# A change to a kernel

A Trainium2 kernel in raw Bass. Each change is traced through the code before it is run; then its result is given, and at the end why.

## The inputs

From the reference program:

~~~python
D_MODEL = 2048
BATCH = 1
SEQ = 256
DEPTH = 1
HEAD_DIM = 128
N_HEADS_SB = (D_MODEL // HEAD_DIM) // 2
N_HEADS_DSA = (D_MODEL // HEAD_DIM) - N_HEADS_SB
SB_WIDTH = N_HEADS_SB * HEAD_DIM
DSA_WIDTH = N_HEADS_DSA * HEAD_DIM
IDX_HEADS = 16
IDX_DIM = 64
TOPK_MAX = 256
ROPE_THETA = 500000.0
ROPE_FRACTION = 4
D_FF = 5504
CONV_WIDTH = 3
Q_BLOCK = 128
EPS = 1e-6
NEG_BIG = -1e30
COL_SIZES = (
    SB_WIDTH, SB_WIDTH, SB_WIDTH,
    DSA_WIDTH, HEAD_DIM, HEAD_DIM,
    IDX_HEADS * IDX_DIM, IDX_DIM,
    IDX_HEADS,
)
IN_COLS = sum(COL_SIZES)
SPLIT_POINTS = tuple(int(v) for v in np.cumsum(COL_SIZES)[:-1])
_first_inputs = first_inputs
_narrow_inputs = first_inputs
DEPTH_2 = 2
CHUNK = 64
A_HEADS = 6
A_DIM = A_HEADS * HEAD_DIM
B_HEADS = 6
B_Q_LORA = 512
B_KV_LORA = 256
B_NOPE = 128
B_ROPE = 64
B_V = 128
B_DIM = B_HEADS * B_V
ROPE_THETA_2 = 10000.0
C_HEADS = 4
C_QK = 64
C_V = 2 * C_QK
C_DIM = C_HEADS * C_V
REL_BUCKETS = 32
REL_MAX_DIST = 128
def setup_inputs(seed=0):
    out = dict(first_inputs(seed))
    for name, value in second_inputs(seed + 1).items():
        if name != "x":
            out[name + "_2"] = value
    return out
def setup_inputs(seed=0):
    import zlib
    import numpy as np
    out = dict(_drawn_inputs(seed))
    spreads = {}
    factors = {'norm_g_2': 8.0,
     'b_forget_2': 4.833,
     'mla_q_norm_g_2': 8.0,
     'w_uq_2': 4.701,
     'mla_kv_norm_g_2': 8.0,
     'w_ukv_2': 3.452,
     'lambda_q1_2': 8.0,
     'lambda_k1_2': 8.0,
     'lambda_q2_2': 64.0,
     'lambda_k2_2': 64.0,
     'diff_subln_g_2': 8.0,
     'rel_bias_2': 2.907,
     'final_norm_g_2': 8.795}
    for name, (base, spread) in spreads.items():
        noise = np.random.default_rng([zlib.crc32(name.encode()), seed]).standard_normal(out[name].shape)
        drawn = base * np.exp(spread * noise) if base else spread * noise
        out[name] = __import__('jax').numpy.asarray(drawn.astype(out[name].dtype))
    for name, factor in factors.items():
        out[name] = (out[name] * factor).astype(out[name].dtype)
    return out
~~~

## The kernel

This version passes the check below. Parts that the changes do not touch are left out, as marked.

~~~python
from contextlib import ExitStack
import numpy as np
import concourse.bass as bass
from concourse import mybir
F32 = mybir.dt.float32
F32R = mybir.dt.float32r
I32 = mybir.dt.int32
ALU = mybir.AluOpType
ACT = mybir.ActivationFunctionType
AX = mybir.AxisListType
P = 128
T = 256
D = 2048
KT = D // P
HD = 128
EPS = 1e-6
# ... lines 17 to 20 left out
QSB, KSB, VSB, QDS, KDS, VDS, QIX, KIX, WIX = 0, 1024, 2048, 3072, 4096, 4224, 4352, 5376, 5440
# ... lines 22 to 68 left out
def build_program(nc, x, c, positions, w_ada, b_ada, norm1_g, w_in, sb_norm_g, dsa_norm_g, w_out, norm2_g,
# ... lines 70 to 76 left out
    with ctx:
        def sb(name, cols, dt=F32):
            return ctx.enter_context(nc.sbuf_tensor(name, [P, cols], dt))
        X = sb("X", 2 * D)
# ... lines 81 to 83 left out
        with nc.sbuf_tensor("BELOW", [P, LATENT[0]], F32), nc.sbuf_tensor("LATHI", [P, 1536], F32R) as LATHI, \
                nc.sbuf_tensor("BETWEEN", [P, LATENT[1] - LATENT[0] - 1536], F32), \
                nc.sbuf_tensor("LATLO", [P, 1536], F32R) as LATLO:
            pass
        BIG = sb("BIG", 2 * W2)
# ... lines 89 to 91 left out
        WK = sb("WK", 3072)
        KX = sb("KX", 256)
        CST = sb("CST", C_W)
        PV = sb("PV", V_W)
        MODC = sb("MODC", 96)
        BADA = sb("BADA", 96)
        SM = sb("SM", 388)
        PS = ctx.enter_context(nc.psum_tensor("PS", [P, 8, 512], F32))
        sems = {}
        def S(name):
            if name not in sems:
                sems[name] = ctx.enter_context(nc.semaphore(name))
            return sems[name]
# ... lines 105 to 114 left out
        Xv = X[:, :].rearrange("p (h d) -> p h d", h=2)
        XN = BIG[:, 0:2 * D].rearrange("p (h d) -> p h d", h=2)
# ... lines 117 to 126 left out
        ST = SM[:, 128:160]
        WCOL = SM[:, 160:176]
        NMX, SUMS, RINV = SM[:, 176:180], SM[:, 180:184], SM[:, 184:188]
# ... lines 130 to 133 left out
        STT_ = SM[:, 228:236]
        TR0 = SM[:, 236:384]
        OSC, R1 = SM[:, 384:386], SM[:, 386:388]
        CB = AD[:, 0:1024].rearrange("p (a k) -> p a k", a=4)
        QN = AD[:, 1024:2560].rearrange("p (i h x) -> p i h x", i=6, h=2)
        QR = AD[:, 2560:3328].rearrange("p (h w) -> p h w", h=2)
# ... lines 140 to 230 left out
        def keep_busy(pe, bank, n):
            for _ in range(n):
                pe.matmul(PS[:, bank, :], ident, CST[:, 0:512], start=True, stop=True)
# ... lines 234 to 236 left out
        def hi(act, gs, reg, per_slot, j, size):
# ... lines 238 to 242 left out
            act.activation(WHI[:, (q % HL) * GR:(q % HL) * GR + size], r, ACT.Copy).then_inc(S("hi_done"), 1)
# ... lines 244 to 276 left out
        def ada_load(sp, u, kt):
# ... lines 278 to 282 left out
            if ada_head(u):
                src = wada_v[:, kt, 0:4096].rearrange("p (v n) -> p v n", v=2)[:, :, 512 * u:512 * u + 512]
                dst = ada_slot(u, kt).rearrange("p (v n) -> p v n", v=2)
            else:
                dst = ada_slot(u, kt)
                src = wada_v[:, kt, u * 1024:u * 1024 + 1024] if isinstance(u, int) else \
                    wada_v[:, kt, bass.ds(u * 1024, 1024)]
            sp.dma_start(dst, src).then_inc(head_in[t % 12] if ada_head(u) else ada_in[kt % 4], 16)
# ... lines 291 to 316 left out
        def ada_reduce(pe, u, bank=7):
# ... lines 318 to 324 left out
        def ada_sum_out(dve, u, bank=7):
            dve.wait_ge(S("ada_sum"), u - 3)
            dve.tensor_copy(ada_acc(u)[:, 0:T], PS[:, bank, 0:T]).then_inc(S("ada_sum_out"), 1)
        def ada_sum_turn(pe, u, bank=7):
            pe.wait_ge(S("ada_sum_out"), u - 3)
# ... lines 330 to 355 left out
        def ada_out(dve, u, bank=7):
            dve.wait_ge(S("ada_red"), u + 1)
            if ada_head(u):
                src = PS[:, 7, T:2 * T].rearrange("p (i v j z) -> p v j i z", i=2, v=2, j=2)
                for v in range(2):
                    mod, b = (t[:, 16 * v + 4 * u:16 * v + 4 * u + 4].rearrange("p (j i) -> p j i", i=2) for t in (MODC, BADA))
                    op = dve.tensor_tensor(mod, src[:, v, :, :, 0], b, ALU.add)
            else:
                src = PS[:, bank, T:2 * T].rearrange("p (i j z) -> p j i z", i=2, j=4)
                mod, b = (t[:, 8 * u:8 * u + 8].rearrange("p (j i) -> p j i", i=2) for t in (MODC, BADA))
                op = dve.tensor_tensor(mod, src[:, :, :, 0], b, ALU.add)
# ... lines 367 to 374 left out
        def chunk_sp(sp, ph, it, par, n=None, ada=None):
            n = n or ph.n
            for s in range(ph.spc):
# ... lines 378 to 380 left out
                src = ph.w[s * 4 * P:s * 4 * P + rows, :].rearrange("(k p) n -> p k n", p=P)
                rs, sem = raw_slot(gs), raw_in[gs % RAW]
                if not ph.gates:
                    cs = it * (2 * ph.n) + par * ph.n
                    sl = slice(cs, cs + n) if isinstance(cs, int) else bass.ds(cs, n)
                    dst = rs[:, 0:(rows // P) * n].rearrange("p (k n) -> p k n", n=n)
                    sp.dma_start(dst, src[:, :, sl]).then_inc(sem, 16)
                else:
                    dst = rs[:, 0:4 * n].rearrange("p (k v n) -> p k v n", v=2, n=n // 2)
                    for v in range(2):
                        cs = it * ph.n + (par * (ph.n // 2) + v * DFF)
                        sl = slice(cs, cs + n // 2) if isinstance(cs, int) else bass.ds(cs, n // 2)
                        sp.dma_start(dst[:, :, v, :], src[:, :, sl]).then_inc(sem, 16)
                if ada is not None:
# ... lines 395 to 403 left out
        def chunk_dve(dve, ph, it, par, n=None, before=None, ada=None):
            for s in range(ph.spc):
# ... lines 406 to 410 left out
                if ada is not None:
                    for kt in ada_kts(ada[1], par * 4 + s):
                        ada_mac(dve, ada[0], kt)
                    if par == 1 and ada[1] == 3 and s == 2:
                        ada_sum_out(dve, ada[0])
                    if par == 1 and ada[1] == 3 and s == 3:
                        ada_out(dve, ada[0])
        def before_of(it, par):
# ... lines 419 to 425 stand in the diff
            kn, o = min(4, pc.kts), 0
            src = pc.w[s * 4 * P:(s * 4 + kn) * P, :].rearrange("(k p) n -> p k n", p=P)
            dst = raw_slot(gs)[:, 0:kn * pc.n].rearrange("p (k n) -> p k n", n=pc.n)
            for c0, n in pc.cols:
                sp.dma_start(dst[:, :, o:o + n], src[:, :, c0:c0 + n]).then_inc(raw_in[gs % RAW], 16)
# ... lines 431 to 438 left out
        def head_pe(pe, q):
            c, s = HEAD[q // 2]
            gi, n = 2 * s + q % 2, 496
            pe.wait_ge(S("h_lo"), gi + 1)
# ... lines 443 to 450 left out
        def first_out(act, pc, count):
            act.wait_ge(S("mm_done"), count)
            for m in range(2):
                bank, o = PS[:, 2 * (pc.cn % 2 if pc.cn > 2 else pc.cn) + m, :], 0
                for i, (c0, n) in enumerate(pc.cols):
                    if pc.tt:
                        op = act.activation(tiles(B1, c0 + 2 * m * P, P, 2),
                                            bank.rearrange("p (j h x) -> p j h x", j=2, h=2), ACT.Copy)
                    else:
                        op = act.activation(B1[:, m, c0:c0 + n], bank[:, o:o + n], ACT.Copy)
# ... lines 461 to 471 left out
        def loads_out(i):
            at = [3] * 4 + [min(t + 7, 31) for t in MAC_OUT[:-4]]
            return [IN_MACS + k for k, t in enumerate(at) if t == i]
        def head_mac(dve, q):
            for m, t in enumerate(MAC_AT):
# ... lines 477 to 499 left out
        LATH, LATL = (t[:, :].rearrange("p (k t) -> p k t", t=T) for t in (LATHI, LATLO))
# ... lines 501 to 515 left out
        def piece_pe(pe, pc, after, stat=None):
            b, n = pc.cn % 2, pc.n
            hh, hl = (LATH, LATL) if pc.kts < 16 else (HHv, HLv)
            for gi in range(2 * pc.spc):
# ... lines 520 to 523 left out
                if stat is not None:
                    pe.wait_ge(S("h_lo"), stat + (pc.kt0 + gi * pc.kg) // 2 + 1)
                parts = []
                for k in range(pc.kg):
                    kt, o = pc.kt0 + gi * pc.kg + k, (q % HL) * GR + k * n
                    for t in range(pc.tt):
                        w = slice(o + t * P, o + (t + 1) * P)
# ... lines 531 to 540 left out
        def piece_out(eng, who, pc):
# ... lines 542 to 548 left out
            for m in range(2) if both else (0,) if who == "act" else (1,):
                src, dst = bank_out(pc, m)
# ... lines 551 to 555 left out
                elif pc.kind == "gate":
                    eng.activation(dst, src, ACT.Silu, scale=OSC[:, m:m + 1]).then_inc(done, 1)
                elif who == "act":
                    eng.activation(dst, src, ACT.Copy, scale=OSC[:, m:m + 1] if pc.kind == "x" else 1.0).then_inc(done, 1)
                elif pc.kind == "x":
                    eng.tensor_scalar(dst, src, OSC[:, m:m + 1], None, ALU.mult).then_inc(done, 1)
                else:
                    eng.tensor_copy(dst, src).then_inc(done, 1)
# ... lines 564 to 566 left out
        def bank_out(pc, m):
# ... lines 568 to 577 left out
            dst = (QR if pc.kind == "q" else B2)[:, :, pc.rest:pc.rest + n]
# ... lines 579 to 589 left out
        def block2_input(eng, who, l, first=None, second=None, beside=None, stat=None, lat_stat=None):
# ... lines 591 to 620 left out
        def out2_start(eng, who, l, tally, chain=None):
            g0 = place[f"w_out_2{l}"][0]
            st0 = tally.at("st")
            def split(i):
                if who == "act":
# ... lines 626 to 628 left out
                    eng.activation(HHR[:, i, :], merged2(i), ACT.Copy).then_inc(S("st_hi"), 1)
# ... lines 630 to 648 left out
        def half_load(sp, gs, j, src):
            if j == 0:
                ge(sp, S("lo_done"), 2 * (gs - 3))
            sp.dma_start(raw_slot(gs)[:, j * GR:(j + 1) * GR], src).then_inc(raw_in[gs % RAW], 16)
        def down_load(sp, i):
            half_load(sp, place["w_down"][0] + i // 2, i % 2, w_down[0][i * P:(i + 1) * P, 0:GR])
        def kout(eng, who, name, w, kts, src, tally, macs=None, wait=None, beside=None, second=None,
# ... lines 656 to 664 left out
            for i in range(2 * kts):
# ... lines 666 to 674 left out
                elif who == "act":
                    if split and i not in split_ahead:
# ... lines 677 to 679 left out
                        eng.activation(sth[:, r, :], src(kt), ACT.Copy).then_inc(S("st_hi"), 1)
                    if i not in ahead:
                        weight_hi(i)
                elif who == "dve":
                    if split and i not in split_ahead:
# ... lines 685 to 687 left out
                        eng.tensor_tensor(stl[:, r, :], src(kt), sth[:, r, :].bitcast(F32), ALU.subtract)\
# ... lines 689 to 714 left out
                if macs:
# ... lines 716 to 718 left out
                    elif who == "dve":
                        for k, t in enumerate(macs):
# ... lines 721 to 739 left out
        def last_two(pe, q, parts):
            def terms(k, t, last):
# ... lines 742 to 744 left out
                return pe.matmul(o, lh, wl, start=False, stop=last)
# ... lines 746 to 756 left out
        def last_four(pe, q, parts, rows):
# ... lines 758 to 770 left out
            for t in (1, 3):
                for k in range(4):
                    mm = terms(k, t)
                    if t == 3:
                        mm.then_inc(S("mm_done"), 1)
# ... lines 776 to 782 stand in the diff
                    eng.wait_ge(S("tile_done"), tally.add("td"))
                else:
                    eng.wait_ge(S("mm_done"), q_end)
            for t in range(4):
                i, n2, h = 4 * c + t, t // 2, t % 2
                col = c * 1024 + n2 * 512
                xs = Xv[:, h, col:col + 512]
                ps = PS[:, 4 * c + t, :]
                k = tally.add("add")
                if not gated:
                    if who == "dve":
                        product_done(t)
                        eng.tensor_tensor(xs, ps, xs, ALU.add).then_inc(S("x_add"), 1)
                    continue
                tmp = WK[:, (i % 4) * 512:(i % 4 + 1) * 512]
                g = tally.add("gated")
                own = own_last and t == 3
                if who == "dve":
                    if between and t == 2:
                        between(eng)
                    product_done(t)
                    if i >= 4:
                        eng.wait_ge(S("x_add"), k - 4)
                    eng.wait_ge(S("gr_row"), rows)
# ... lines 807 to 820 stand in the diff
            for step in range(3):
                chain(dve.tensor_tensor(t, y, y, ALU.mult))
                chain(dve.scalar_tensor_tensor(t, t, -0.5, ms, ALU.mult, ALU.mult))
                if step < 2:
                    chain(dve.scalar_tensor_tensor(y, t, 1.5, y, ALU.add, ALU.mult))
            dve.scalar_tensor_tensor(r, t, 1.5, y, ALU.add, ALU.mult).then_inc(S("rm_r"), 1)
        def rms(eng, who, parts, widths, tally, chain=None):
            n = len(parts)
            sq = tally.add("rm_sq", n)
            k = tally.add("rm")
            s, ms, y, r, t = ST[:, 0:n], ST[:, 8:8 + n], ST[:, 16:16 + n], ST[:, 24:24 + n], STT_[:, 0:n]
            if who == "act":
                for i, (src, junk) in enumerate(parts):
                    eng.activation(junk, src, ACT.Square, accum_out=ST[:, i:i + 1]).then_inc(S("rm_sq"), 1)
            elif who == "dve":
                eng.wait_ge(S("rm_sq"), sq)
                i = 0
                while i < n:
                    j = i
                    while j < n and widths[j] == widths[i]:
                        j += 1
                    op = eng.tensor_scalar(ms[:, i:j], s[:, i:j], 1.0 / widths[i], EPS, ALU.mult, ALU.add)
                    i = j
                chain(op)
# ... lines 845 to 852 stand in the diff
                               accum_out=ST[:, 2 * n + h:2 * n + h + 1]).then_inc(S("rm_sq"), 1)
        def xn_junk(n, h):
            return XN[:, h, n * 512:(n + 1) * 512]
        def b1_junk(n, h):
            return B1[:, h, QSB + n * 512:QSB + (n + 1) * 512]
        def rms_x(eng, who, x0, tally, chain=None):
            sq = tally.add("rm_sq", 8)
# ... lines 860 to 871 stand in the diff
        FG = WK[:, 0:D]
        def last_x(h, n):
            return Xv[:, h, n * 512:(n + 1) * 512]
        def final_gain(dve, h, n, sq, tally):
            dve.wait_ge(S("rm_sq"), sq)
            tally.add("x_g")
            dve.tensor_tensor(last_x(h, n), last_x(h, n), FG[:, n * 512:(n + 1) * 512], ALU.mult).then_inc(S("x_g"), 1)
        def final_tail(eng, who, tally, chain=None):
            td, sq, rm, x0 = tally.at("td"), tally.at("rm_sq"), tally.at("rm"), 28
            q_end = 2 * place["w_out_21"][0] + 32
            def square(h, n, k):
                eng.wait_ge(S("x_add"), x0 + k)
                eng.activation(xn_junk(n, h), last_x(h, n), ACT.Square, accum_out=ST[:, 2 * n + h:2 * n + h + 1])\
                   .then_inc(S("rm_sq"), 1)
            def add(h, n):
                eng.tensor_tensor(last_x(h, n), PS[:, 2 * n + h, :], last_x(h, n), ALU.add).then_inc(S("x_add"), 1)
            def root(h):
                col = lambda c: ST[:, c + h:c + h + 1]
                total, ms, half, y, t = col(10), col(12), col(14), col(16), col(18)
                chain(eng.scalar_tensor_tensor(total, col(8), col(4), col(6), ALU.add, ALU.add))
                eng.tensor_scalar(half, total, -0.5 / D, -0.5 * EPS, ALU.mult, ALU.add)
                chain(eng.tensor_scalar(ms, total, 1.0 / D, EPS, ALU.mult, ALU.add))
                chain(eng.tensor_scalar(y.bitcast(I32), ms.bitcast(I32), -0.5, RSQRT_SEED, ALU.mult, ALU.add))
# ... lines 895 to 900 left out
            def scaled_gain(h, n):
                eng.scalar_tensor_tensor(last_x(h, n), last_x(h, n), ST[:, 24 + h:25 + h], FG[:, n * 512:(n + 1) * 512],
                                         ALU.mult, ALU.mult).then_inc(S("y_dve"), 1)
            def scaled(h, a, b):
                eng.activation(Xv[:, h, a:b], Xv[:, h, a:b], ACT.Copy, scale=ST[:, 24 + h:25 + h])\
                   .then_inc(S("y_act"), 1)
            if who == "dve":
                chain(eng.tensor_tensor(ST[:, 8:10], ST[:, 0:2], ST[:, 2:4], ALU.add))
# ... lines 909 to 913 left out
                eng.wait_ge(S("rm_sq"), sq + 2)
# ... lines 915 to 921 left out
                eng.wait_ge(S("rm_sq"), sq + 4)
                root(1)
                scaled_gain(1, 3)
                eng.tensor_scalar(last_x(1, 2), last_x(1, 2), ST[:, 25:26], None, ALU.mult).then_inc(S("y_dve"), 1)
# ... lines 926 to 936 left out
        def prep_norm(eng, who, tally, chain=None, x0=None, before_scale=None):
            if x0 is None:
                k = rms(eng, who, [(Xv[:, h, :], XN[:, h, :]) for h in range(2)], [D, D], tally, chain)
            else:
                k = rms_x(eng, who, x0, tally, chain)
            tally.add("xn", 2)
            if before_scale:
# ... lines 944 to 954 stand in the diff
        def prep_w_in(who, tally):
            def go(eng, kp):
                if who == "pe":
                    if kp < 7:
                        ge(eng, S("h_dve"), kp)
                    else:
                        eng.wait_ge(S("ada_out"), 4)
                turn_split(eng, who, kp, tally, lambda j, h: XN[:, h, (2 * kp + j) * P:(2 * kp + j + 1) * P],
                           lambda kt: SCOL[:, kt:kt + 1], lambda kt: MODC[:, kt:kt + 1], 6 if kp < 7 else 7)
# ... lines 964 to 970 stand in the diff
            x0 = 8 + 8 * l
            def go(eng, kp):
                if who == "pe":
                    eng.wait_ge(S("x_add"), x0 + 2 * (kp // 2 + 1))
# ... lines 975 to 978 left out
                turn_split(eng, who, kp, tally, lambda j, h: Xv[:, h, (2 * kp + j) * P:(2 * kp + j + 1) * P],
                           scale, None, X_BANKS[kp], TAIL[:, 0:1024])
# ... lines 981 to 990 left out
        def late_x(who, prep, add=None):
            at = {"pe": {1: (4,), 2: (5, 6), 3: (7,)}, "dve": {3: (4,), 4: (5,), 5: (6,), 6: (7,)},
                  "act": {4: (4,), 5: (5,), 6: (6,), 7: (7,)}}[who]
            hooks = {gi: (lambda e, kps=kps: [prep(e, kp) for kp in kps]) for gi, kps in at.items()}
# ... lines 995 to 1001 stand in the diff
            if who == "pe":
                if bank is None:
                    ge(eng, S("h_dve"), t0 - 3)
# ... lines 1005 to 1024 stand in the diff
                eng.wait_ge(S("h_act"), t0 + 1)
                eng.tensor_tensor(hl, f, hh.bitcast(F32), ALU.subtract).then_inc(S("h_lo"), 1)
        def input_norm(who, l, tally, chain=None):
            def stats(eng):
                if who == "act" and l == 0:
                    eng.wait_ge(S("x_add"), 16)
                if who == "act" and l == 1:
                    eng.wait_ge(S("x_add"), 24)
                rms(eng, who, [(Xv[:, h, :], XN[:, h, :]) for h in range(2)], [D, D], tally, chain)
                if who == "dve":
                    chain(eng.tensor_copy(R1, ST[:, 24:26]))
            def final_norm(eng, h):
                eng.wait_ge(S("fin_in"), 16)
                eng.scalar_tensor_tensor(Xv[:, h, :], Xv[:, h, :], R1[:, h:h + 1], AD[:, 1024:1024 + D],
                                         ALU.mult, ALU.mult).then_inc(S("x_fin"), 1)
            def again(eng):
                if who == "act":
                    eng.wait_ge(S("x_fin"), 2)
                rms(eng, who, [(Xv[:, h, :], XN[:, h, :]) for h in range(2)], [D, D], tally, chain)
            def signal_scale(eng):
                op = eng.tensor_tensor(OSC, R1, ST[:, 24:26], ALU.mult) if l == 0 else eng.tensor_copy(OSC, R1)
# ... lines 1046 to 1074 left out
        def turn(eng, who, jobs, tally, bank=None):
            for src, dst, nj, scale in jobs:
                m = tally.at("tr")
                tally.add("tr")
                b = 4 + m % 4 if bank is None else bank
                mine = who == ("act" if m % 2 == 0 else "dve")
                if who == "pe":
                    if bank is None:
# ... lines 1083 to 1086 left out
                    for j in range(nj):
                        for h in range(2):
                            mm = eng.transpose(PS[:, b, (2 * j + h) * P:(2 * j + h + 1) * P], src(j, h), ident)
                    mm.then_inc(S("tr_full"), 1)
                elif mine:
                    eng.wait_ge(S("tr_full"), m + 1)
                    pb = PS[:, b, 0:nj * T].rearrange("p (j h x) -> p j h x", j=nj, h=2)
                    if scale is None:
                        if who == "act":
                            op = eng.activation(dst, pb, ACT.Copy)
                        else:
                            op = eng.tensor_copy(dst, pb)
                    else:
                        for j in range(nj):
                            if who == "act":
                                op = eng.activation(dst[:, j], pb[:, j], ACT.Copy, scale=scale[j])
                            else:
                                op = eng.tensor_scalar(dst[:, j], pb[:, j], scale[j], None, ALU.mult)
# ... lines 1105 to 1118 left out
        def softmax_steps(eng, who, jobs, tally, chain=None, banks=None):
# ... lines 1120 to 1173 left out
            def dve_logits(i):
# ... lines 1175 to 1179 left out
                for hf in range(2):
                    eng.tensor_tensor_reduce(blk(LG[b], hf), blk(scores(job, m), hf), job["mask"](hf, b),
                                             -job["scale"], 3e38, ALU.add, ALU.min,
                                             NMX[:, 2 * b + hf:2 * b + hf + 1]).then_inc(S("sm_lg"), 1)
            def act_exp(i):
# ... lines 1185 to 1188 left out
                for hf in range(2):
                    eng.wait_ge(S("sm_lg"), 2 * m + hf + 1)
                    eng.activation(blk(PR[b], hf), blk(LG[b], hf), ACT.Exp, bias=NMX[:, 2 * b + hf:2 * b + hf + 1],
                                   scale=-1.0, accum_out=SUMS[:, 2 * b + hf:2 * b + hf + 1]).then_inc(S("sm_p"), 1)
            def act_pt(i):
# ... lines 1194 to 1199 left out
                eng.activation(PT[u % 2], bank(1)[:, 0:384], ACT.Copy).then_inc(S("sm_pt_out"), 1)
# ... lines 1201 to 1237 left out
        def rope(eng, chain, view, start, heads, pitch, off, half, cos, sin, tmp):
# ... lines 1239 to 1242 left out
            t = [tmp[:, i * n:(i + 1) * n].rearrange("p (h a x) -> p h a x", h=2, a=heads) for i in range(4)]
# ... lines 1244 to 1261 left out
        def up_pe(pe, it, par, nt, stat=None, after=None, ada=None):
            cn = it * 2 + par
            for s in range(up.spc):
                gs, reg = slot_of(up, it, par, s)
                for j in range(2):
# ... lines 1267 to 1274 stand in the diff
                    pe.wait_ge(S("hi_done"), reg * 2 + (q + 1))
# ... lines 1276 to 1281 stand in the diff
                    if hi_first:
                        pe.wait_ge(S("h_lo"), stat + 1)
                        for k, t in tiles_:
                            pe.matmul(ffn_tile(par, t), WHI[:, wt[k, t]], HLv[:, k, :], start=False, stop=False)
# ... lines 1286 to 1293 left out
                    if ada is not None and par == 1 and ada[1] == 3 and gi == 3:
                        ada_reduce(pe, ada[0])
                    if ada is not None and par == 1 and ada[1] == 3 and gi == 5:
# ... lines 1297 to 1300 left out
        def ffn_act_tap2(act, it, par, nt):
# ... lines 1302 to 1305 left out
            for t in range(2 * nt):
                op = act.activation(T1[:, t, :], ffn_tile(par, t), ACT.Identity, scale=ffn_w(3, t, nt),
                                    bias=ffn_w(0, t, nt))
# ... lines 1309 to 1324 left out
        def ffn_dve_gate(dve, cn, nt):
            n = nt * T
            dve.wait_ge(S("ff_silu"), cn + 1)
            o = slice(cn * 2 * T, cn * 2 * T + n) if isinstance(cn, int) else bass.ds(cn * (2 * T), n)
            dve.tensor_tensor(BIG[:, o], WK[:, n:2 * n], EG[:, 0:n], ALU.mult).then_inc(S("ff_out"), 1)
        def ffn_pool_taps(pool, cn, nt):
            f = slice(2 * cn, 2 * cn + nt) if isinstance(cn, int) else bass.ds(cn * 2, nt)
# ... lines 1332 to 1338 left out
        def gate_row_out(eng, who, z):
# ... lines 1340 to 1344 left out
            elif who == "act":
                eng.wait_ge(S("gr_turn"), z + 1)
                eng.activation(GTMP, PS[0:KT, 7 - z, 0:P], ACT.Copy).then_inc(S("gr_tmp"), 1)
# ... lines 1348 to 1351 left out
        def gate_row_in(sp, z, c, dst):
            row = gate_dram[z].ap().rearrange("(c k) p -> c (k p)", c=2)[c:c + 1, :]
            sp.dma_start(dst, row.broadcast_to((P, 1024))).then_inc(S("gr_row"), 16)
# ... lines 1355 to 1359 left out
        def run_up(eng, who, prep, stat=None, tally=None):
            def pair(it, pars, ada=None, stat=None, gate=False):
                for par in pars:
# ... lines 1363 to 1365 left out
                    pit, ppar = before_of(it, par)
                    pc = None if first else (it * 2 + (par - 1))
                    if who == "sp":
                        chunk_sp(eng, up, it, par, n, ada)
# ... lines 1370 to 1376 stand in the diff
                              first_hooks(who, prep, 4) if first else {0: lambda e: gate_row_out(e, who, 1)} if gate and par else None,
                              ada)
                        if isinstance(it, int) and 1 <= cn <= 3:
                            idle_turns(eng, 6)
# ... lines 1381 to 1386 left out
                            prep(eng, kp)
                    elif who == "act":
                        chunk_act(eng, up, it, par, n, {
                            4: lambda e: (gate_row_out(e, who, 1) if gate and par else None,
# ... lines 1391 to 1396 stand in the diff
                           .then_inc(S("h_lo"), 1)
                        up_lo(eng, 1)
                        for q in range(2, 8):
                            prep(eng, q)
# ... lines 1401 to 1406 left out
                    elif who == "pool" and first:
                        tally.add("ts")
                        eng.wait_ge(S("h_lo"), stat + 1)
# ... lines 1410 to 1413 left out
            pair(0, (0, 1), stat=stat)
# ... lines 1415 to 1435 left out
        HF, LF = SPARE[:, 0:2 * D], SPARE[:, 2 * D:4 * D]
# ... lines 1437 to 1498 left out
        def sb_exp_act(act, hp):
# ... lines 1500 to 1502 left out
            act.activation(SBE[hp], SBE[hp], ACT.Exp, scale=-1.0).then_inc(S("sb_exp"), 1)
        def sb_ln_act(act, hp):
            act.wait_ge(S("sb_exp"), hp + 1)
            act.activation(SBE[hp], SBE[hp], ACT.Ln, bias=1.0).then_inc(S("sb_l"), 1)
# ... lines 1507 to 1525 left out
        def ds_norm(eng, who, tally, chain=None):
# ... lines 1527 to 1555 left out
        SC = TAIL1[:, 2150:2534]
        MD, SCW = WK[:, 2304:2688], WK[:, 2688:3072]
# ... lines 1558 to 1572 left out
        def ix_act(act, gi):
            act.wait_ge(S("ix_mm"), gi + 1)
            ge(act, S("ix_used"), gi - 1)
            act.activation(RL[:, gi % 2, :].rearrange("p (a n) -> p a n", a=2), PS[:, 4:6, :], ACT.Relu,
                           scale=1.0 / 32).then_inc(S("ix_relu"), 1)
# ... lines 1578 to 1597 left out
        def topk_step(dve, chain, k):
# ... lines 1599 to 1603 left out
            elif k <= TOPK // 8:
                src = SC if k == 1 else SCW
# ... lines 1606 to 1632 left out
        def turn1(eng, who, k):
            src, dst, nj = turn_jobs1()[k]
# ... lines 1635 to 1665 left out
        def block1_beside(eng, who, tally, chain=None):
# ... lines 1667 to 1722 left out
        def norm_turn(eng, who, k):
# ... lines 1724 to 1729 left out
            elif who == ("act" if k % 2 == 0 else "dve"):
                eng.wait_ge(S("m1_full"), k + 1)
                pb = PS[:, 4 + k, :].rearrange("p (j h x) -> p j h x", j=2, h=2)
                for j in range(2):
                    dst, sc = tiles(B1, KSB + 2 * k * P, P, 2)[:, j], PV[:, V_SB + 2 * k + j:V_SB + 2 * k + j + 1]
# ... lines 1735 to 1753 left out
        def stick_breaking_rest(eng, who, tally, chain=None):
# ... lines 1755 to 1874 left out
        def forget_step(eng, who, l):
# ... lines 1876 to 1881 left out
            def act_ln():
# ... lines 1883 to 1885 left out
                eng.activation(fa, fa, ACT.Exp, scale=-1.0).then_inc(S("fx_steps"), 1)
                eng.wait_ge(S("fx_steps"), 2 * l + 2)
                eng.activation(fa, fa, ACT.Ln, bias=1.0).then_inc(S("fx_ln"), 1)
# ... lines 1889 to 1905 left out
            def act_rows():
                eng.wait_ge(S("cum_turn"), l + 1)
                eng.activation(CTMP, PS[0:12, 6, P:T], ACT.Copy).then_inc(S("cum_tmp"), 1)
# ... lines 1909 to 1917 left out
        def block2_beside(eng, who, l, tally, chain=None):
# ... lines 1919 to 1984 left out
        def block2_tail(eng, who, l, tally, chain=None):
# ... lines 1986 to 2009 left out
        def latent_split(eng, who, l, kp, tally):
# ... lines 2011 to 2013 left out
            turn_split(eng, who, kp, tally, lambda j, h: b2(h, col(2 * kp + j)), sc, None,
                       dst=tuple(t[:, kp * 512:(kp + 1) * 512] for t in (LATHI, LATLO)))
        def latent_norm(eng, part, l, tally, chain=None):
# ... lines 2017 to 2035 left out
        def diff_stats(eng, who, l, tally, chain=None):
# ... lines 2037 to 2052 left out
        def _(sp):
            ty = Tally()
            sp.dma_start(TR0[:, 0:16], c.rearrange("a (p k) -> p (a k)", p=P)).then_inc(S("c_in"), 16)
            for u in range(4):
                for kt in range(KT):
                    ada_load(sp, u, kt)
                    if u == 0 and kt in (1, 4):
                        h = kt // 4
                        sp.dma_start(Xv[:, h, :], x[0, h * P:(h + 1) * P, :]).then_inc(S("x_in"), 16)
# ... lines 2062 to 2101 left out
            for h, o, by_act, by_dve in ((0, 0, 1, 0), (0, 1024, 2, 1), (1, 1024, 2, 3), (1, 0, 3, 3)):
                sp.wait_ge(S("y_act"), by_act)
                ge(sp, S("y_dve"), by_dve)
                sp.dma_start(out[0, h * P:(h + 1) * P, o:o + 1024], Xv[:, h, o:o + 1024]).then_inc(S("y_out"), 16)
            sp.wait_ge(S("y_out"), 64)
        @block.scalar
        def _(act):
# ... lines 2109 to 2111 left out
            act.activation(TR0[:, 32:48], TR0[:, 0:16], ACT.Exp, scale=-1.0).then_inc(S("c_exp"), 1)
# ... lines 2113 to 2170 left out
            for l in range(2):
# ... lines 2172 to 2176 left out
                kout(act, "act", f"w_out_2{l}", w_out_2[l], 16, merged2, ty, beside=early_x("act", 1, prep, None) if l == 0
                     else lambda e, kt: (rms_x_squares(e, 24, 0, xn_junk), ty.add("rm_sq", 4)) if kt == 8 else None,
# ... lines 2179 to 2183 left out
        def _(dve):
# ... lines 2185 to 2272 left out
            def add_out(e, kt):
                if kt == 1:
                    kout_add(e, "dve", "w_out", 16, 0, ty, True, GROW1, 32)
                if kt == 6:
                    ada_sum_out(e, 8, 1)
                if kt == 8:
                    ada_out(e, 8, 1)
# ... lines 2280 to 2286 stand in the diff
               .then_inc(S("scol"), 1)
            dve.wait_ge(S("scol"), 5)
            dve.wait_ge(S("x_add"), 8)
            prep_norm(dve, "dve", ty, chain, x0=0)
            run_up(dve, "dve", prep_turn("dve", lambda kt: SCOL[:, kt:kt + 1], lambda kt: MODC[:, 48 + kt:49 + kt], ty),
                   stat=ty.at("ts"))
# ... lines 2293 to 2297 left out
            def gains(i):
                if i == 0:
                    dve.wait_ge(S("fin_in"), 32)
                final_gain(dve, i % 2, i // 2, ty.add("rm_sq"), ty)
# ... lines 2302 to 2313 left out
        def _(pool):
# ... lines 2315 to 2320 left out
            for z in range(2):
                kout_add(pool, "pool", "w_out", 16, z, ty, True, own_last=z == 1)
            run_up(pool, "pool", prep, stat=ty.at("ts"), tally=ty)
# ... lines 2324 to 2345 left out
        def _(pe):
# ... lines 2347 to 2350 left out
            rows = BIG[:, 2 * D:2 * D + 6 * P].rearrange("p (t x) -> p t x", t=6)
# ... lines 2352 to 2356 left out
            normed(pe, 2)
# ... lines 2358 to 2396 left out
                    ada_reduce(e, 8, 1)
                if kt == 6:
                    ada_sum_turn(e, 8, 1)
            kout(pe, "pe", "w_out", w_out[0], 16, None, ty, beside=reduce_8, order=W_OUT_ORDER,
# ... lines 2401 to 2407 stand in the diff
            run_up(pe, "pe", prep_turn("pe", None, None, ty), stat=ty.at("ts"))
            keep_busy(pe, 7, 5)
            pe.wait_ge(S("ff_conv"), UPN)
            stat = ty.at("ts")
            prep = prep_x("pe", 0, None, ty)
            kout(pe, "pe", "w_down", w_down[0], FT, None, ty, beside=early_x("pe", 0, prep, None))
            for l in range(2):
                base = ty.at("ts") + 4
                block2_input(pe, "pe", l, first=late_x("pe", prep), second=input_norm("pe", l, ty),
                             beside=block2_beside(pe, "pe", l, ty), stat=stat, lat_stat=lambda base=base: base)
                stat = ty.at("ts")
# ... lines 2419 to 2427 left out
def kernel(**inputs):
# ... lines 2429 to 2436 left out
    args["out"] = nc.dram_tensor("out", (1, T, D), F32, kind="ExternalOutput").ap()
# ... lines 2438 to 2440 left out
~~~

## The check

Each version is built for the chip and then run in the instruction-level simulator with its race detector on. The run must end, and the outputs must be finite and agree with the reference within bounds. A version can fail by a data race, a semaphore race, a deadlock, NaN or inf, wrong values, a read of memory that it has not written, or a refusal by the build. The simulator fills memory that was never written with NaN and refuses most reads of bytes that still belong to an earlier tile.

## Change 1, to the kernel above

~~~diff
--- before.py
+++ after.py
@@ -419,7 +419,8 @@
             return (it, 0) if par == 1 else (it - 1, 1)
         def first_hooks(who, prep, lead=3):
             if who == "pe":
-                return {gi: (lambda e, kp=gi + lead: prep(e, kp)) for gi in range(8 - lead)}
+                return {gi: (lambda e, kp=gi + lead: (normed(e, 5) if kp == lead else None, prep(e, kp)))
+                        for gi in range(8 - lead)}
             return {gi: (lambda e, kp=gi: prep(e, kp)) for gi in range(8)}
         def slot_sp(sp, pc, gs, s):
             ge(sp, S("lo_done"), 2 * (gs - 3))
@@ -776,7 +777,7 @@
                 if t == 1:
                     mm.then_inc(S("tile_done"), 1)
         def kout_add(eng, who, name, kts, c, tally, gated, gate_row=None, rows=64, own_last=False, between=None,
-                     before_own=None):
+                     after_own=None):
             q_end = 2 * place[name][0] + (c + 1) * kts
             def product_done(t):
                 if c == 1 and t < 3:
@@ -807,14 +808,13 @@
                     row = gate_row[c][:, n2 * 512:(n2 + 1) * 512]
                     eng.tensor_tensor(tmp, ps, row, ALU.mult).then_inc(S("x_gated"), 1)
                     if own:
-                        if before_own:
-                            before_own(eng)
                         eng.wait_ge(S("x_gated"), g)
-                        eng.wait_ge(S("x_add"), k - 1)
-                        eng.tensor_tensor(xs, xs, tmp, ALU.add).then_inc(S("x_add"), 1)
+                        eng.tensor_tensor(xs, xs, tmp, ALU.add).then_inc(S("x_own"), 1)
+                        if after_own:
+                            after_own(eng)
                 elif who == "pool" and not own:
                     eng.wait_ge(S("x_gated"), g)
-                    eng.tensor_tensor(xs, xs, tmp, ALU.add).then_inc(S("x_add"), 1)
+                    eng.tensor_tensor(xs, xs, tmp, ALU.add).then_inc(S("x_add"), 2 if own_last and t == 2 else 1)
         RSQRT_SEED = 1597463007.0
         def rsqrt(dve, r, y, t, ms, chain):
             chain(dve.tensor_scalar(y.bitcast(I32), ms.bitcast(I32), -0.5, RSQRT_SEED, ALU.mult, ALU.add))
@@ -845,8 +845,12 @@
                 rsqrt(eng, r, y, t, ms, chain)
                 eng.wait_ge(S("rm_r"), k)
             return k
-        def rms_x_squares(act, x0, c, junk):
-            for i in range(4 * c, 4 * c + 4):
+        def own_square(dve):
+            dve.wait_ge(S("x_own"), 1)
+            dve.tensor_tensor_reduce(xn_junk(3, 1), Xv[:, 1, 1536:2048], Xv[:, 1, 1536:2048], 1.0, 0.0, ALU.mult, ALU.add,
+                                     ST[:, 7:8]).then_inc(S("rm_sq"), 1)
+        def rms_x_squares(act, x0, c, junk, last=None):
+            for i in range(4 * c, last or 4 * c + 4):
                 n, h = i // 2, i % 2
                 act.wait_ge(S("x_add"), x0 + i + 1)
                 act.activation(junk(n, h), Xv[:, h, n * 512:(n + 1) * 512], ACT.Square,
@@ -860,12 +864,11 @@
             k = tally.add("rm")
             ms, y, r, t = ST[:, 8:10], ST[:, 16:18], ST[:, 24:26], STT_[:, 0:2]
             if who == "act":
-                rms_x_squares(eng, x0, 1, xn_junk)
+                rms_x_squares(eng, x0, 1, xn_junk, 7)
             elif who == "dve":
                 eng.wait_ge(S("rm_sq"), sq)
-                chain(eng.tensor_tensor(ST[:, 0:4], ST[:, 0:4], ST[:, 4:8], ALU.add))
-                chain(eng.tensor_tensor(ST[:, 0:2], ST[:, 0:2], ST[:, 2:4], ALU.add))
-                chain(eng.tensor_scalar(ms, ST[:, 0:2], 1.0 / D, EPS, ALU.mult, ALU.add))
+                chain(eng.tensor_reduce(R1, ST[:, 0:8].rearrange("p (n h) -> p h n", h=2), AX.X, ALU.add))
+                chain(eng.tensor_scalar(ms, R1, 1.0 / D, EPS, ALU.mult, ALU.add))
                 rsqrt(eng, r, y, t, ms, chain)
                 eng.wait_ge(S("rm_r"), k)
             return k
@@ -944,11 +947,16 @@
                 before_scale(eng)
             if who == "act":
                 eng.wait_ge(S("rm_r"), k)
-            for sl in (slice(0, 512), slice(512, D)):
+            for i, sl in enumerate((slice(0, 512), slice(512, D)) if x0 is None else
+                                   (slice(0, 256), slice(256, 1024), slice(1024, D))):
+                if who == "dve" and i == 2:
+                    break
                 if who == "act":
                     eng.activation(XN[:, 0, sl], Xv[:, 0, sl], ACT.Copy, scale=ST[:, 24:25]).then_inc(S("xn_act"), 1)
                 elif who == "dve":
                     eng.tensor_scalar(XN[:, 1, sl], Xv[:, 1, sl], ST[:, 25:26], None, ALU.mult).then_inc(S("xn_dve"), 1)
+        def last_scaled(dve):
+            dve.tensor_scalar(XN[:, 1, 1024:D], Xv[:, 1, 1024:D], ST[:, 25:26], None, ALU.mult).then_inc(S("xn_dve"), 1)
         def normed(pe, n):
             pe.wait_ge(S("xn_act"), n)
             pe.wait_ge(S("xn_dve"), n)
@@ -964,7 +972,8 @@
             return go
         def prep_turn(who, scale, bias, tally):
             return lambda eng, kp: turn_split(eng, who, kp, tally, lambda j, h: XN[:, h, (2 * kp + j) * P:
-                                                                                  (2 * kp + j + 1) * P], scale, bias)
+                                                                                  (2 * kp + j + 1) * P], scale, bias,
+                                              halves=kp == 0)
         X_BANKS = [0, 1, 0, 1, 4, 5, 6, 7]
         assert all(place[f"w_in_2{l}"][1] % 2 == 1 for l in range(2))
         def prep_x(who, l, scale, tally):
@@ -995,7 +1004,7 @@
             if who == "dve":
                 hooks[2] = add
             return hooks
-        def turn_split(eng, who, kp, tally, src, scale, bias, bank=None, ft=None, dst=None):
+        def turn_split(eng, who, kp, tally, src, scale, bias, bank=None, ft=None, dst=None, halves=False):
             t0 = tally.at("ts")
             tally.add("ts")
             pb = PS[:, 4 + t0 % 4 if bank is None else bank, :]
@@ -1005,20 +1014,32 @@
                 for j in range(2):
                     for h in range(2):
                         mm = eng.transpose(pb[:, (2 * j + h) * P:(2 * j + h + 1) * P], src(j, h), ident)
+                    if halves and j == 0:
+                        mm.then_inc(S("half_tr"), 1)
                 mm.then_inc(S("h_tr"), 1)
                 return
             f = (WK if ft is None else ft)[:, (t0 % 2) * 512:(t0 % 2 + 1) * 512]
             hh, hl = dst or (HH[:, kp * 512:(kp + 1) * 512], HLO[:, kp * 512:(kp + 1) * 512])
             if who == "dve":
-                eng.wait_ge(S("h_tr"), t0 + 1)
+                if halves:
+                    eng.wait_ge(S("half_tr"), 1)
+                else:
+                    eng.wait_ge(S("h_tr"), t0 + 1)
                 ge(eng, S("h_lo"), t0 - 1)
                 for j in range(2):
                     kt = 2 * kp + j
+                    if halves and j == 1:
+                        op.then_inc(S("half_dve"), 1)
+                        eng.wait_ge(S("h_tr"), t0 + 1)
                     op = eng.tensor_scalar(f[:, j * T:(j + 1) * T], pb[:, j * T:(j + 1) * T], scale(kt),
                                            None if bias is None else bias(kt), ALU.mult,
                                            ALU.bypass if bias is None else ALU.add)
                 op.then_inc(S("h_dve"), 1)
             elif who == "act":
+                if halves:
+                    eng.wait_ge(S("half_dve"), 1)
+                    eng.activation(hh[:, 0:T], f[:, 0:T], ACT.Copy).then_inc(S("half_act"), 1)
+                    hh, f = hh[:, T:2 * T], f[:, T:2 * T]
                 eng.wait_ge(S("h_dve"), t0 + 1)
                 eng.activation(hh, f, ACT.Copy).then_inc(S("h_act"), 1)
             elif who == "pool":
@@ -1267,8 +1288,10 @@
                     q, gi = 2 * gs + j, 2 * s + j
                     if gi == 0:
                         ge(pe, S("ff_conv"), cn - 1)
-                    if stat is not None:
-                        pe.wait_ge(S("h_lo" if gi else "h_act"), stat + gi + 1)
+                    if stat is not None and gi:
+                        pe.wait_ge(S("h_lo"), stat + gi + 1)
+                    elif stat is not None:
+                        pe.wait_ge(S("half_act"), 1)
                     tiles_ = [(k, t) for k in range(2) for t in range(2 * nt)]
                     wt = {(k, t): slice((q % HL) * GR + (k * 2 * nt + t) * P, (q % HL) * GR + (k * 2 * nt + t + 1) * P)
                           for k, t in tiles_}
@@ -1276,6 +1299,8 @@
                     hi_first = stat is not None and gi == 0
                     for k, t in tiles_:
                         kt, o = 2 * gi + k, ffn_tile(par, t)
+                        if hi_first and (k, t) == (1, 0):
+                            pe.wait_ge(S("h_act"), stat + 1)
                         pe.matmul(o, WHI[:, wt[k, t]], HHv[:, kt, :], start=kt == 0 and t % 2 == 0, stop=False)
                         if not hi_first:
                             pe.matmul(o, WHI[:, wt[k, t]], HLv[:, kt, :], start=False, stop=False)
@@ -1370,7 +1395,7 @@
                     elif who == "pe":
                         if first:
                             for kp in range(4):
-                                if kp == 2:
+                                if kp == 1:
                                     normed(eng, 4)
                                 prep(eng, kp)
                         up_pe(eng, it, par, 2 if n is None else 1, stat if first else None,
@@ -1391,6 +1416,7 @@
                                           ffn_act_tap2(e, pit, ppar, 2)), 7: lambda e: ffn_act_silu(e, pc, 2)})
                     elif who == "dve" and first:
                         prep(eng, 0)
+                        last_scaled(eng)
                         prep(eng, 1)
                         eng.wait_ge(S("h_act"), stat + 1)
                         eng.tensor_tensor(HLO[:, 0:512], WK[:, 0:512], HH[:, 0:512].bitcast(F32), ALU.subtract)\
@@ -2280,7 +2306,8 @@
             kout(dve, "dve", "w_out", w_out[0], 16, merged1_src, ty, macs=MAC_OUT, beside=add_out, order=W_OUT_ORDER,
                  ahead=(0, 8, 9), early=stick_breaking_rest(dve, "dve", ty, chain), wait=stick_breaking_rows("dve"))
             kout_add(dve, "dve", "w_out", 16, 1, ty, True, GROW1, 32, own_last=True, between=lambda e: up_lo(e, 0),
-                     before_own=lambda e: ada_sum_out(e, 9, 2))
+                     after_own=lambda e: ada_sum_out(e, 9, 2))
+            own_square(dve)
             ada_out(dve, 9, 2)
             dve.wait_ge(S("ada_out"), 10)
             dve.scalar_tensor_tensor(SCOL, MODC[:, 64:80], 1.0, PV[:, V_N2:V_N2 + 16], ALU.add, ALU.mult)\
@@ -2401,7 +2428,7 @@
                  early=stick_breaking_rest(pe, "pe", ty))
             ada_reduce(pe, 9, 2)
             ada_sum_turn(pe, 9, 2)
-            keep_busy(pe, 3, 6)
+            keep_busy(pe, 3, 4)
             pe.wait_ge(S("ada_out"), 10)
             prep_norm(pe, "pe", ty)
             normed(pe, 3)
~~~

### Trace

1. Hunks in order.
- `first_hooks` (pe): adds `normed(e, 5)` before `prep(e, lead)`; `xn_act`, `xn_dve`.
- `kout_add`: `before_own` becomes `after_own`; the own add increments the new `x_own`, its wait on `x_add` goes; Pool's add at `own_last and t == 2` increments `x_add` by 2.
- `own_square`: DVE square-sum of `Xv[:, 1, 1536:2048]` into `ST[:, 7:8]`; `rms_x_squares` gains `last`.
- `rms_x`: ACT stops at 7; DVE reduces `ST[:, 0:8]` into `R1`.
- `prep_norm`: three slices when `x0` is given; DVE leaves the third to `last_scaled`.
- `prep_turn`, `turn_split`: `halves` for `kp == 0`; `half_tr`, `half_dve`, `half_act`; PSUM bank `pb`, `f`, `hh`.
- `up_pe`: at `gi == 0` waits `half_act`, later `h_act`.
- `run_up`: `normed(eng, 4)` moves to `kp == 1`; `last_scaled` after `prep(eng, 0)`.
- DVE program: `own_square`; PE: `keep_busy(pe, 3, 4)`.

2. `x_add` for `w_out`. Pool calls z = 0 (four adds, 1 to 4) and z = 1 with `own_last`: t = 0 gives 5, t = 1 gives 6, t = 2 gives 8. The total stays 8, so `dve.wait_ge(S("x_add"), 8)` and the later constants 16, 24, 28 keep their meaning. DVE's waits `k - 4` for i = 4..7 need values 4 or less. ACT's squares i = 4, 5, 6 wait for 5, 6, 7. The value 7 is never held; the jump from 6 to 8 meets it, and that single increment belongs to tile i = 6, which is the tile read (`n = 3, h = 0`). One producer up to 8, so no ambiguity arises.

3. Own add. `tmp` for i = 7 is `WK[:, 1536:2048]`, written by DVE, then `wait_ge(S("x_gated"), g)`. `xs` is `Xv[:, 1, 1536:2048]`, which Pool does not write in this call. The removed wait `x_add >= k - 1` only ordered the increments of the shared semaphore; `x_own` has one producer. Does anything that relied on `x_add >= 8` for the own tile lose cover? ACT's scaling reads only h = 0 and waits on `rm_r`; DVE's reads of h = 1 follow `wait_ge(S("x_own"), 1)`. Covered.

4. `own_square`. It writes `XN[:, 1, 1536:2048]` and `ST[:, 7]`, the same places ACT's square i = 7 wrote (`2 * 3 + 1 = 7`). `rm_sq`: four from the c = 0 squares, three from ACT, one from DVE, 8 in all, equal to `tally.add("rm_sq", 8)`. DVE waits for the full `sq`, which needs all eight. Some earlier readers of that `XN` range are in lines left out. The argument pattern follows the call in `dve_logits` (out, two inputs, scale, seed, two ops, accumulator); both inputs are SBUF from partition 0.

5. `rms_x`. `"p (n h) -> p h n"` with h = 2 sums columns 0, 2, 4, 6 into `R1[:, 0]` and 1, 3, 5, 7 into `R1[:, 1]`, matching `ST[:, 2 * n + h]`. `chain` sits between reduce and use. `R1` is next written in `input_norm`, later in DVE's program. The values are unchanged.

6. `xn` counts. First norm (`x0 is None`): 2 each. Second: ACT slices 0:256, 256:1024, 1024:2048 give 3, 4, 5; DVE gives 3, 4, then 5 from `last_scaled`. PE: `normed(pe, 3)` before kp = 0 (columns 0:256); `normed(4)` before kp = 1..3 (256:1024); `normed(5)` at kp = lead = 4 (1024 onward). Each range matches. Deadlock? `last_scaled` follows DVE's `prep(eng, 0)`, which needs `h_tr` of kp = 0, which needs only count 3. No cycle forms.

7. The half split for kp = 0, PE side. `pb = PS[:, 4 + t0 % 4, :]` is one bank of 512 fp32 columns (`PS` is `[P, 8, 512]`). The four transposes write:
- j = 0, h = 0: columns 0:128
- j = 0, h = 1: columns 128:256, `then_inc(S("half_tr"), 1)`
- j = 1, h = 0: columns 256:384
- j = 1, h = 1: columns 384:512, `then_inc(S("h_tr"), 1)`
No wait stands between the second and third transpose. Each output spans all 128 partitions, so all four quadrants.

8. DVE side. `eng.wait_ge(S("half_tr"), 1)`, then `ge(eng, S("h_lo"), t0 - 1)`, then `tensor_scalar(f[:, 0:256], pb[:, 0:256], ...)`. The wait on `h_tr` comes only at j = 1, after that read. Does another wait order the read after the j = 1 transposes? `h_lo >= t0 - 1` belongs to turns of the earlier `w_in` phase and says nothing about these transposes. Does PE hold the j = 1 transposes until DVE's read ends? PE never waits on `half_dve`; its only wait in `turn_split`, `h_dve >= t0 - 3`, precedes all four transposes. So VectorE's read of columns 0:256 is unordered against TensorE's writes to columns 256:512 of the same bank and the same quadrants. The Trainium skill, "PSUM — Partial Sum Buffer", states that two engines on one bank and quadrant at once raise a collision error even at disjoint columns, that the hardware does not arbitrate, and that guarding must go by bank, not by address. Before the change the wait on `h_tr` covered the whole bank. This is a PSUM bank conflict that no semaphore closes.

9. ACT side. `half_dve >= 1`, copy `f[:, 0:256]` to `hh[:, 0:256]`, increment `half_act`; then `h_dve >= t0 + 1` and the second half. DVE's j = 1 write goes to `f[:, 256:512]`, disjoint SBUF bytes. The later subtraction over `HH[:, 0:512]` waits on `h_act >= stat + 1`, attached only to the second copy; whether that covers the first copy rests on ScalarE completion order. The PSUM page gives the ScalarE queue as strict FIFO, but completion order is not stated there, so this stays a lesser question, and it comes after step 8.

10. `up_pe` at gi = 0. k = 0 reads `HHv[:, 0, :]`, columns 0:256 of `HH`, after `half_act >= 1`; `(k, t) == (1, 0)` waits on `h_act` before `HHv[:, 1, :]`. `hi_first` defers the `HLv` terms behind `h_lo`. On PE, DVE and ACT `prep_turn` serves only `run_up`, so each half semaphore is incremented once. Sound.

11. `ada_sum_out(e, 9, 2)` moves after the own add and still precedes `ada_out`; PE's `ada_sum_turn` waits on it, with no cycle back. `keep_busy` with four matmuls in place of six changes timing only.

12. Weighing. Counts on `x_add`, `rm_sq` and `xn_*` close, values are preserved, and no deadlock appears. The unordered pair of step 8 is present on every schedule, since neither side waits on the other, and it is met at the first turn of `run_up`, ahead of the question in step 9. The forecast is a data race reported as a PSUM bank conflict between DVE's read of `pb[:, 0:256]` and PE's j = 1 transposes.

Verdict before the run: it fails with a data race (chance of passing: 12 in 100).

### Result

The version failed with a data race.

~~~text
PsumBankConflict: PSUM bank conflict (core 0): DVE READ(PS) and the earlier PE WRITE(PS) both use PSUM bank 4, partitions 0-31, and nothing orders them: the earlier instruction is PE instruction #2397 and engine DVE is only synchronized with PE instructions through #2395.
Prior Instruction I-11821 :  PE Matmult out=[dt.float32@PS_set+2432:[[4096, 128], [1, 128]]] in=[dt.float32@CST_set:[[1560, 128], [1, 128]], dt.float32@BIG_set+2176:[[13452, 128], [1, 128]]] start_tensor_calc=True stop_tensor_calc=True is_transpose=True tile_size=(128, 128) tile_position=(0, 0)  update:S[h_tr]++1
Current Instruction I-5746 : DVE TensorScalarPtr wait:S[h_lo]>=7 out=[dt.float32@WK_set:[[3072, 128], [1, 256]]] in=[dt.float32@PS_set+2048:[[4096, 128], [1, 256]], dt.float32@SM_set+112:[[388, 128], [1, 1]], dt.float32@MODC_set+48:[[96, 128], [1, 1]]] op0=AluOpType.mult reverse0=False op1=AluOpType.add reverse1=False apply_transpose=False is_tensor_scalar_addr=False is_scalar_tensor_tensor=False is_tensor_tensor_scan=False negate_second_output=False  update:S[half_dve]++1
~~~

## Trying a fix

Step 8 found this. I-5746 is DVE's `half_dve` read; I-11821 is the `h_tr` transpose at `PS_set+2432`, which is bank 4, column 384. PE must wait on `half_dve` after `half_tr`; the split stays and no further bank is needed.

~~~diff
--- before.py
+++ after.py
@@ -1017,4 +1017,5 @@
                     if halves and j == 0:
                         mm.then_inc(S("half_tr"), 1)
+                        eng.wait_ge(S("half_dve"), 1)
                 mm.then_inc(S("h_tr"), 1)
                 return
~~~

DVE's first read now ends before PE writes columns 256:512, and the existing `h_tr` wait orders the second read. DVE needs only `half_tr` and the older `h_lo` count for its first half, so no cycle forms. The single `half_dve` increment serves both PE and ACT. The remaining risk is a race that the first one hid, in the moved scaling, the own square or the early HH half, whose surroundings are partly left out. Chance of passing: 85 in 100.

The patched version passed the check.

The run confirms that PE's wait on `half_dve` closes the conflict and causes no deadlock; the patched version was not run on a chip. The patch cures the fault. It gives up the overlap of DVE's first read with the j = 1 transposes, while `half_tr` and ACT's early half copy stay. Putting the j = 1 half in another bank might keep that overlap, but no run tested it. The other hunks passed together; none was tested alone.

## Why change 1 failed

The rule that decides goes by bank and quadrant: the Trainium skill, "PSUM — Partial Sum Buffer", states that two engines on one bank and quadrant at once collide whatever their columns. Before the change, `eng.wait_ge(S("h_tr"), t0 + 1)` ahead of both reads protected the bank. On a chip, by that page, overlapping accesses end the run with status 1004, and colliding reads mostly return wrong data (not run).

The trace in hindsight. The forecast was right, and steps 7 and 8 decided it; both hold. The doubt of step 9 stands in the patched version too, which keeps `half_dve` and the two-part copy; the simulator accepts it, which settles nothing about the chip. Steps 3, 4 and 5 rested partly on left-out lines: calls that wait on `x_add`, earlier readers of `XN`, DVE's call of `input_norm`. The patched version keeps those edits, and the check found no fault there. Step 5's "The values are unchanged", and with it "values are preserved" in step 12, is too strong: the four partial sums of each half are now added in another order, so fp32 rounding may differ in the last bits, though the patched version passed the check within its bounds.

To carry over. When an engine's wait on PE is moved earlier so that it can read part of a PSUM tile, check whether the remaining PE writes land in the same bank and quadrant; disjoint columns do not make the overlap safe. The rule is the same for any two of TensorE, VectorE and ScalarE, two reads included, and a semaphore that keeps the accesses apart satisfies it.
